# A change to a kernel

A Trainium2 kernel in raw Bass. Each change is traced through the code before it is run; then its result is given, and at the end why.

## The inputs

From the reference program:

~~~python
D_MODEL = 1024
BATCH = 1
SEQ = 512
DEPTH = 2
GRID_W = 64
CTX_LEN = 256
HEAD_DIM = 64
ROPE_THETA = 10000.0
EPS = 1e-6
Q_BLOCK = 128
NEG = -1e30
A_HEADS = 4
A_DQK = 64
A_DV = 2 * A_DQK
B_HEADS = 8
B_KV_HEADS = 2
B_DH = 64
WINDOW = 128
C_HEADS = 8
C_Q_RANK = 256
C_KV_RANK = 128
C_NOPE = 64
C_ROPE = 32
C_DV = 64
D_HEADS = 4
D_DK = 64
D_DV = 128
D_GATE_RANK = 16
D_GATE_TAU = 16.0
D_CHUNK = 64
P_HEADS = 8
P_NKEYS = 128
P_EXPERTS = P_NKEYS * P_NKEYS
P_DKEY = 256
P_TOPK = 16
P_TOK_BLOCK = 128
EVEN_SIZES = (A_HEADS * 2 * A_DQK, A_HEADS * 2 * A_DQK, A_HEADS * A_DV,
              B_HEADS * B_DH, B_KV_HEADS * B_DH, B_KV_HEADS * B_DH)
ODD_SIZES = (C_Q_RANK, C_KV_RANK, C_ROPE,
             D_HEADS * D_DK, D_HEADS * D_DK, D_HEADS * D_DV, D_GATE_RANK, D_GATE_RANK, D_HEADS * D_DV)
EVEN_IN = sum(EVEN_SIZES)
ODD_IN = sum(ODD_SIZES)
kernel_name = "hybrid_diffusion_diffattn_swa_mla_gla_peer"
F32 = jnp.float32
~~~

The reference program's inputs, by name, type and shape:

~~~text
x: float32 [1, 512, 1024]
c: float32 [1, 1024]
ctx: float32 [1, 256, 1024]
c_ctx: float32 [1024]
w_mod: float32 [2, 1024, 6144]
b_mod: float32 [2, 6144]
norm1: float32 [2, 1024]
norm2: float32 [2, 1024]
e_w_in: float32 [1, 1024, 2304]
e_w_out: float32 [1, 1024, 1024]
a_qn: float32 [1, 64]
a_kn: float32 [1, 64]
a_lq1: float32 [1, 64]
a_lk1: float32 [1, 64]
a_lq2: float32 [1, 64]
a_lk2: float32 [1, 64]
a_gn: float32 [1, 128]
b_qn: float32 [1, 64]
b_kn: float32 [1, 64]
b_sink: float32 [1, 8]
o_w_in: float32 [1, 1024, 1984]
o_w_out: float32 [1, 1024, 1024]
c_gq: float32 [1, 256]
c_gkv: float32 [1, 128]
c_wq_up: float32 [1, 256, 768]
c_wkv_up: float32 [1, 128, 1024]
c_qn: float32 [1, 96]
c_kn: float32 [1, 96]
d_wg_f: float32 [1, 16, 256]
d_bg_f: float32 [1, 256]
d_wg_b: float32 [1, 16, 256]
d_bg_b: float32 [1, 256]
d_gn: float32 [1, 128]
p_wq: float32 [2, 1024, 2048]
p_keys: float32 [2, 8, 2, 128, 128]
p_u: float32 [2, 16384, 1024]
p_v: float32 [2, 16384, 1024]
~~~

## The kernel

This version passes the check below. Parts that the changes do not touch are left out, as marked.

~~~python
from contextlib import ExitStack, contextmanager
import numpy as np
import concourse.bass as bass
from concourse import mybir
P = 128
D = 1024
KC = D // P
CTX, SEQ = 256, 512
CT, XT = CTX // P, SEQ // P
NT = CT + XT
TOK = NT * P
BANK = 512
# ... lines 13 to 16 left out
A_HEADS, A_DQK, A_DV = 4, 64, 128
B_HEADS, B_KV, B_DH = 8, 2, 64
# ... lines 19 to 22 left out
C_HEADS, C_NOPE, C_ROPE, C_DV = 8, 64, 32, 64
C_DQ = C_NOPE + C_ROPE
SOON = 2
G_HEADS, G_DK, G_DV, G_CHUNK, G_RANK, G_TAU = 4, 64, 128, 64, 16, 16.0
CQ, CKV, KPE, DQ, DK, DV, GF, DR = 0, 256, 384, 416, 672, 928, 1440, 1472
ODD_IN = 1984
PH, NK, TOPK = 8, 128, 16
SLOTS = PH * TOPK
# ... lines 31 to 48 left out
class Stage:
    def __init__(self, nc, name):
        self.nc, self.name, self.ctx = nc, name, ExitStack()
        self.used = []
# ... lines 53 to 55 left out
        for sem in self.used:
            self.nc.sync.sem_clear(sem)
        return self.ctx.__exit__(*err)
    def sb(self, name, shape, dt=F32):
        return self.ctx.enter_context(self.nc.sbuf_tensor(f"{self.name}_{name}", shape, dt))
    def sem(self, name):
        self.used.append(self.ctx.enter_context(self.nc.semaphore(f"{self.name}_{name}")))
        return self.used[-1]
    def pool_dma_sems(self, m, name, n):
        return [m.ctx.enter_context(self.nc.semaphore(f"{self.name}_{name}{i}")) for i in range(n)]
    def sems(self, name, n):
        return [self.sem(f"{name}{i}") for i in range(n)]
class Table:
    def __init__(self):
        self.items = {}
    def put(self, slot, item):
        self.items.setdefault(slot, []).append(item)
    def __call__(self, slot):
        return self.items.get(slot, ())
class Modulation:
    COLS = 4
    def __init__(self, m, a, s, layer, groups, ring, banks):
        self.m, self.a, self.layer, self.groups, self.ring, self.banks = m, a, layer, groups, ring, banks
        self.pieces = KC * len(groups)
        self.w = s.sb("mod_w", [P, ring, self.COLS * BANK])
        self.bias, self.row = s.sb("mod_bias", [P, 2, BANK]), s.sb("mod_row", [P, 2, BANK])
        self.loaded, self.used = s.sems("mod_loaded", ring), s.sem("mod_used")
        self.bias_loaded = s.sems("mod_bias_loaded", 2)
        self.row_ready, self.stored = s.sem("row_ready"), s.pool_dma_sems(m, "mod_stored", 2)
    def chunk(self, g, j):
        c = self.groups[g] * self.COLS + j
        return slice(32 * j, 32 * j + 2), slice(c * BANK, (c + 1) * BANK)
    def load(self, sp, n):
        g, k, q = n // KC, n % KC, n % self.ring
        if n >= self.ring:
            sp.wait_ge(self.used, n - self.ring + 1)
        sp.dma_start(self.w[:, q], self.a["w_mod"][self.layer, self.groups[g], k]).then_inc(self.loaded[q], 16)
        if k == 0:
            if g >= 2:
                sp.wait_ge(self.row_ready, self.COLS * (g - 1))
            for j in range(self.COLS):
                part, cols = self.chunk(g, j)
                sp.dma_start(self.bias[part, g % 2], self.a["b_mod"][self.layer:self.layer + 1, cols].broadcast_to([2, BANK]))\
                    .then_inc(self.bias_loaded[g % 2], 16)
    def sync(self, sp):
        for n in range(self.pieces):
            self.load(sp, n)
# ... lines 103 to 112 stand in the diff
        dve.wait_ge(self.used, KC * (g + 1))
        dve.wait_ge(self.bias_loaded[g % 2], 16 * self.COLS * (g // 2 + 1))
        if g >= 2:
# ... lines 116 to 122 stand in the diff
            queue.wait_ge(self.row_ready, self.COLS * (g + 1))
            for j in range(self.COLS):
                part, cols = self.chunk(g, j)
# ... lines 126 to 131 stand in the diff
        den = s.sb("den", [P, 2, KC])
        c_loaded, exp_done, silu_done = s.sem("c_loaded"), s.sem("exp_done"), s.sem("silu_done")
        mods = Modulation(m, a, s, 0, [0], KC, (0, 1))
# ... lines 135 to 137 left out
        with nc.Block() as block:
            @block.sync
            def _(sp):
                sp.dma_start(craw[:, 0, :], a["c"].rearrange("o (p k) -> p (o k)", k=KC)).then_inc(c_loaded, 16)
                sp.dma_start(craw[:, 1, :], a["c_ctx"].rearrange("(p k) -> p k", k=KC)).then_inc(c_loaded, 16)
                mods.sync(sp)
            @block.scalar
            def _(act):
# ... lines 146 to 152 left out
                act.dma_start(m.R[:, 0:CT, :], a["ctx"].rearrange("b (t p) d -> p (b t) d", p=P)).then_inc(streams_loaded, 16)
                act.dma_start(m.R[:, CT:NT, :], a["x"].rearrange("b (t p) d -> p (b t) d", p=P)).then_inc(streams_loaded, 16)
                act.dma_start(m.ident[:, :], a["ident"]).then_inc(streams_loaded, 16)
# ... lines 156 to 160 left out
            def _(pe):
                pe.wait_ge(silu_done, 1)
                for n in range(mods.pieces):
                    mods.tensor(pe, n)
# ... lines 165 to 170 stand in the diff
                dve.reciprocal(den[:, :, :], den[:, :, :])
                dve.drain()
                dve.tensor_tensor(m.csil[:, :, 2:4].rearrange("p k s -> p s k"), craw[:, :, :], den[:, :, :],
# ... lines 174 to 188 left out
            def _(pool):
                mods.store(pool)
class NormVectors:
    def __init__(self, m, a, s, layer, sub, gain_name, streams):
        self.m, self.a, self.layer, self.gain_name, self.streams = m, a, layer, gain_name, streams
        self.shift_at, self.scale_at = 3 * sub * D, (3 * sub + 1) * D
        self.gain, self.loaded = s.sb("gain", [P, D]), s.sem("vectors_loaded")
        self.scale = {st: s.sb(f"scale{st}", [P, D]) for st in streams}
        self.shift = {st: s.sb(f"shift{st}", [P, D]) for st in streams}
        self.all_loaded = 16 * (1 + 2 * len(streams))
    def load(self, sp):
        sp.dma_start(self.gain[:, :], rows(self.a[self.gain_name][self.layer:self.layer + 1, :])).then_inc(self.loaded, 16)
        for st in self.streams:
            for dst, at in ((self.scale[st], self.scale_at), (self.shift[st], self.shift_at)):
                sp.dma_start(dst[:, :], rows(self.m.mods[self.layer, st:st + 1, at:at + D])).then_inc(self.loaded, 16)
# ... lines 204 to 208 left out
        turned, copied, scaled, kept = s.sem("turned"), s.sem("copied"), s.sem("scaled"), s.sem("kept")
        with nc.Block() as block:
            @block.sync
            def _(sp):
                if prefetch:
                    prefetch(sp)
                if keep is not None:
                    sp.wait_ge(scaled, 1)
                    sp.dma_start(keep, scale[0][0:1, :]).then_inc(kept, 16)
                    sp.wait_ge(kept, 16)
# ... lines 219 to 248 left out
            def _(pe):
                for n, t in enumerate(tiles):
                    pe.wait_ge(h_ready, n + 1)
                    if n >= 2:
                        pe.wait_ge(copied, n - 1)
                    for k in range(KC):
                        tr = pe.transpose(m.ps[:, 2 * (n % 2) + k // 4, (k % 4) * P:(k % 4 + 1) * P],
                                          h_of(t)[:, k * P:(k + 1) * P], m.ident[:, :])
                    tr.then_inc(turned, 1)
class ProjectWeights:
    def __init__(self, nc, m, s, weight, chunk, gate=None):
        self.weight, self.chunk, self.gate = weight, chunk, gate
        self.pairs = weight.shape[1] // chunk // 2
        self.w = s.sb("w", [P, 2, KC, chunk])
        self.loaded = s.sems("loaded", 2)
        if gate is not None:
            self.g, self.g_loaded = s.sb("g", [P, 2, D]), s.sem("g_loaded")
    def load(self, sp, q, i):
        sp.dma_start(self.w[:, q], self.weight[:, ds((i * 2 + q) * self.chunk, self.chunk)]
                     .rearrange("(k p) n -> p k n", p=P)).then_inc(self.loaded[q], 16)
# ... lines 269 to 274 left out
def project(nc, m, name, pre, tiles, out=None, landed=None):
    pairs, chunk, gate, w, loaded = pre.pairs, pre.chunk, pre.gate, pre.w, pre.loaded
    n_t = len(tiles)
    body = 2 * n_t
    with Stage(nc, name) as s:
        used = s.sems("used", 2)
# ... lines 281 to 285 left out
        with nc.Block() as block:
            @block.sync
            def _(sp):
                for i in range(1, pairs):
                    for q in range(2):
                        sp.wait_ge(used[q], i)
                        pre.load(sp, q, i)
                if landed is not None:
                    sp.wait_ge(*landed)
# ... lines 295 to 310 left out
                def evict(eng, copy, parity):
                    with repeat(eng, pairs) as i:
                        for c in range(parity, body, 2):
                            q, t, b, use = c // n_t, tiles[c % n_t], c % 4, c // 4
                            eng.wait_ge(done[b], i * (body // 4) + use + 1)
                            copy(out[:, t, ds((i * 2 + q) * chunk, chunk)], m.ps[:, b, 0:chunk]).then_inc(free[b], 1)
                @block.scalar
                def _(act):
                    evict(act, act.copy, 0)
                @block.vector
                def _(dve):
                    evict(dve, dve.tensor_copy, 1)
            else:
# ... lines 324 to 337 left out
                def _(pool):
                    for c in range(body):
                        q, t = c // n_t, tiles[c % n_t]
                        cols = slice(q * chunk, (q + 1) * chunk)
                        pool.wait_ge(scaled, c + 1)
                        pool.tensor_tensor(m.R[:, t, cols], m.R[:, t, cols], tmp[:, c % 2, :], ALU.add)\
                            .then_inc(added, 1)
Q0, K0, V0 = 0, 1024, 1664
KA, KB, VA, VB = 0, 512, 640, 1152
KV_W = 1280
def q_of(m, t):
    return m.Qc[:, t, :] if t < CT else m.R[:, t, :]
class InWeights:
    def __init__(self, m, a, s):
        self.m, self.src = m, a["e_w_in"]
        self.w = s.sb("w", [P, 2, 2, KC, BANK // 2])
        self.loaded = s.sems("loaded", 2)
    ORDER = (2, 0, 1, 3, 4)
    def load(self, sp, n):
        for half in range(2):
            c = 2 * self.ORDER[n] + half
            if c < EVEN_IN // 256:
                sp.dma_start(self.w[:, n % 2, half].rearrange("p k n -> p (k n)"), self.src[c]).then_inc(self.loaded[n % 2], 16)
# ... lines 361 to 367 stand in the diff
    units = [(n, t) for n in range(len(ORDER)) for t in range(NT)]
# ... lines 369 to 374 stand in the diff
        if c < 2:
            return q_of(m, t)[:, c * BANK:(c + 1) * BANK]
        return m.KV[:, t, (c - 2) * BANK:min((c - 1) * BANK, KV_W)]
# ... lines 378 to 383 stand in the diff
        near, far = s.sb("near", [P, 2, 8, HD]), s.sb("far", [P, 2, 8, HD])
        tables_loaded, used = s.sem("tables_loaded"), s.sem("used")
        done, free = s.sem("done"), s.sems("free", 4)
        squared, summed, rooted = s.sem("squared"), s.sem("summed"), s.sem("rooted")
        scaled, near_ready, rotated, copied = s.sem("scaled"), s.sem("near_ready"), s.sem("rotated"), s.sem("copied")
        def pairs(x, which):
            return x.rearrange("p g (f two) -> p g f two", two=2)[:, :, :, which]
        def heads(x, u):
            return x[:, 0:groups(u) * HD].rearrange("p (g d) -> p g d", d=HD)
        roped = [u for u in range(N_NORM) if units[u][1] >= CT]
        with nc.Block() as block:
            @block.sync
            def _(sp):
# ... lines 397 to 400 left out
                done_loads = 0
# ... lines 402 to 408 stand in the diff
            def _(pe):
                for u, (n, t) in enumerate(units):
                    halves = 1 if ORDER[n] == 4 else 2
                    if t == 0:
                        pe.wait_ge(pre.loaded[n % 2], 16 * (2 * (n // 2) + halves))
                    if u >= 4:
                        pe.wait_ge(free[u % 4], u // 4)
                    for k in range(KC):
                        mm = pe.matmul(m.ps[:, u % 4, 0:halves * 256], m.hT[:, k, t * P:(t + 1) * P],
                                       pre.w[:, n % 2, 0:halves, k, :], start=(k == 0), stop=(k == KC - 1))
                    mm.then_inc(done, 1)
                    if t == NT - 1:
                        pe.drain()
# ... lines 422 to 427 stand in the diff
                    act.wait_ge(done, u + 1)
# ... lines 429 to 436 left out
                def values(u):
                    n, t = units[u]
                    act.wait_ge(done, u + 1)
                    if ORDER[n] == 3:
# ... lines 441 to 447 stand in the diff
                        root(u - 1)
# ... lines 449 to 451 left out
            def _(dve):
                def total(u):
# ... lines 454 to 456 left out
                    dve.tensor_reduce(ss[:, u % 2, 0:groups(u)], heads(sq[:, u % 2], u), AX.X, ALU.add).then_inc(summed, 1)
# ... lines 458 to 485 left out
                for u in range(N_NORM + 1):
                    if u < N_NORM:
                        total(u)
                    if u:
                        dve.drain()
# ... lines 491 to 500 stand in the diff
                for i, u in enumerate(roped):
# ... lines 502 to 505 left out
                    pool.tensor_tensor(near[:, u % 2, 0:g, :], heads(dst(u), u),
# ... lines 507 to 537 stand in the diff
        self.top, self.bias, self.den, self.rec, self.sunk = (
            s.sb(x, [P, 2, 2]) for x in ("top", "bias", "den", "rec", "sunk"))
        self.scored, self.biased, self.exped, self.mixed = (s.sem(x) for x in ("scored", "biased", "exped", "mixed"))
        self.turned, self.copied, self.valued, self.taken = (s.sem(x) for x in ("turned", "copied", "valued", "taken"))
# ... lines 542 to 545 left out
        self.at = {name: Table() for name in names}
        self.rounds, self.first_round, self.mixes, mixes = [], [], [], 0
        self.end = []
        for n, (t, i) in enumerate(units):
            b, a_head = begin[n], i < A_HEADS
            parts = [(0 if a_head else c, j) for c in range(1 if a_head else 2) for j in range(len(self.blocks(n)))]
# ... lines 552 to 587 left out
        parts = [(c, *run) for c in range(2) for run in self.runs(n, c)]
        banks = [{(p[0] * self.width + p[1]) // BANK for p in parts if p[0] == c} for c in range(2)]
# ... lines 590 to 594 left out
        m, KV = self.m, self.m.KV
# ... lines 596 to 682 left out
    def scalar(self, act, slot):
# ... lines 684 to 690 left out
        for n in self.at["exp"](slot):
# ... lines 692 to 694 left out
            if n:
                act.wait_ge(self.turned, self.first_round[n])
# ... lines 697 to 701 left out
            if i >= A_HEADS:
                for c in range(2):
                    h = i - A_HEADS + 4 * c
                    e = act.activation(self.sunk[:, n % 2, c:c + 1], m.sink[:, h:h + 1], ACT.Exp, bias=self.bias[:, n % 2, c:c + 1])
# ... lines 706 to 712 stand in the diff
                                   st.sb("probs", [P, 2, CT * P]), st.sb("probsT", [P, 2, BANK]), CT * P, 2 + t, 1, 4 + 2 * t, 5 + 2 * t))
        slots = heads[1].end[-1] + 1
        steps = [slots * n // mods.pieces for n in range(mods.pieces)]
        with nc.Block() as block:
            @block.sync
            def _(sp):
# ... lines 719 to 732 stand in the diff
                            mods.vector(dve, g)
                    for h in heads:
# ... lines 735 to 738 left out
            @block.gpsimd
            def _(pool):
# ... lines 741 to 747 stand in the diff
    QW, KVW, GW, HN = C_HEADS * C_DQ, C_HEADS * (C_NOPE + C_DV), 2 * G_HEADS * G_DK, C_HEADS
    with Stage(nc, "lt") as s:
# ... lines 750 to 760 left out
        cleared, loaded, vec_loaded, ms_cleared, ms_rooted, lat_scaled = (s.sem(x) for x in (
            "cleared", "loaded", "vec_loaded", "ms_cleared", "ms_rooted", "lat_scaled"))
        turned, lat_ready, kv_upped, q_upped, gates_taken = (s.sem(x) for x in (
# ... lines 764 to 793 left out
                def turn(t):
                    pe.wait_ge(lat_scaled, t + 1)
                    if t:
                        pe.wait_ge(lat_ready, t)
                    cols = [(CKV, P), (GF, 2 * G_RANK)] + ([(CQ, P), (CQ + P, P)] if t >= CT else [])
                    for n, (c, w) in enumerate(cols):
                        tr = pe.transpose(m.ps[0:w, 0, n * P:(n + 1) * P], m.Z[:, t, c:c + w], m.ident[:, :])
                    tr.then_inc(turned, 1)
# ... lines 802 to 967 left out
        self.top, self.bias, self.den, self.rec = (s.sb(x, [P, 2]) for x in ("top", "bias", "den", "rec"))
        (self.turned, self.copied, self.scored, self.biased, self.exped, self.normed, self.valued, self.taken) = (
            s.sem(x) for x in ("turned", "copied", "scored", "biased", "exped", "normed", "valued", "taken"))
# ... lines 971 to 975 left out
        self.at = {name: Table() for name in ("prepare", "k_copy", "score", "find", "exp", "norm", "turn", "copy", "value", "take")}
        put = lambda name, slot, item: self.at[name].put(slot, item)
# ... lines 978 to 1068 left out
class LinearUnits:
# ... lines 1070 to 1076 left out
        self.qT, self.kT = s.sb("qT", [P, 4, XT * P]), s.sb("kT", [P, 4, XT * P])
# ... lines 1078 to 1082 left out
        self.bank = bank
# ... lines 1084 to 1088 left out
        self.at = {name: Table() for name in ("gate", "silu", "sums", "exps", "scale", "turn", "copy", "kv", "update", "product",
                                              "mask", "output", "out_take", "root", "finish")}
        put = lambda name, slot, item: self.at[name].put(slot, item)
# ... lines 1092 to 1129 left out
        A, B, C, _ = self.banks()
# ... lines 1131 to 1201 left out
        for _ in self.at["gate"](slot):
# ... lines 1203 to 1245 left out
        for _ in self.at["finish"](slot):
# ... lines 1247 to 1254 left out
    def scalar(self, act, slot):
        m = self.m
        A, B, C, _ = self.banks()
# ... lines 1258 to 1283 left out
        for _ in self.at["root"](slot):
# ... lines 1285 to 1293 left out
            def _(sp):
                linear.sync(sp)
            @block.tensor
            def _(pe):
                for slot in range(slots):
                    latent.tensor(pe, slot)
                    linear.tensor(pe, slot)
            @block.vector
            def _(dve):
                for slot in range(slots):
                    latent.vector(dve, slot)
                    linear.vector(dve, slot)
            @block.scalar
            def _(act):
                for slot in range(slots):
                    linear.scalar(act, slot)
                    latent.scalar(act, slot)
# ... lines 1311 to 1329 left out
def expert_numbers(dve, m, layer, t, best, pos, at_, iota, hot, posf, part, partf, num, shift, total, shifted, chosen, exped):
# ... lines 1331 to 1351 left out
    dve.tensor_scalar(m.expert[:, t % 2, :], num[:, 0, :], float(layer * NK * NK), None, ALU.add).then_inc(chosen, 1)
    dve.wait_ge(exped, 1)
    dve.tensor_reduce(total, shift, AX.X, ALU.add)
    dve.drain()
    dve.reciprocal(total, total)
# ... lines 1357 to 1363 stand in the diff
                            bass.IndirectOffsetOnAxis(ap=m.expert[:, t % 2, slot % SLOTS:slot % SLOTS + 1], axis=0),
                            ).then_inc(m.landed[r], 16)
def first_choice(nc, m, a, layer, tiles, stream, w_out, first, src_of, h_of, grouped=False):
    NH, RING = 2 * PH, 4
    NU = 2 * NH
    HTURN, EXP_AT = 8, 26
    keep = m.n2_scale[layer]
# ... lines 1371 to 1378 stand in the diff
        sc, rest = s.sb("sc", [P, NH, NK]), s.sb("rest", [P, 4, NK])
        cand, left = s.sb("cand", [P, 2, TOPK * TOPK]), s.sb("left", [P, 2, TOPK * TOPK])
        posf, shift, total = s.sb("posf", [P, NH, TOPK]), s.sb("shift", [P, PH, TOPK]), s.sb("total", [P, PH])
        part, partf, num = s.sb("part", [P, 2, SLOTS], U32), s.sb("partf", [P, 2, SLOTS]), s.sb("num", [P, 2, SLOTS])
# ... lines 1383 to 1386 left out
        o_loaded, q_loaded = s.sems("o_loaded", KC), s.sems("q_loaded", RING)
# ... lines 1388 to 1392 left out
        def cols(n):
# ... lines 1394 to 1400 stand in the diff
                for k in range(KC):
                    sp.dma_start(w_o[:, k, :], w_out[k * P:(k + 1) * P, :]).then_inc(o_loaded[k], 16)
                sp.dma_start(gate[:, :], rows(mods[stream:stream + 1, 2 * D:3 * D])).then_inc(gate_loaded, 16)
                sp.dma_start(gain[:, :], rows(a["norm2"][layer:layer + 1, :])).then_inc(vec_loaded, 16)
                sp.dma_start(scale[:, :], rows(mods[stream:stream + 1, 4 * D:5 * D])).then_inc(vec_loaded, 16)
                sp.dma_start(shift_row[:, :], rows(mods[stream:stream + 1, 3 * D:4 * D])).then_inc(vec_loaded, 16)
# ... lines 1407 to 1417 left out
            def _(pool):
                pool.wait_ge(out_done, 4)
                pool.wait_ge(chosen, 1)
                for slot in range(EARLY):
                    gather(pool, m, a, slot, 0)
            @block.tensor
            def _(pe):
                def turn(n):
                    if grouped:
                        pe.wait_ge(o_ready, n + 1)
                    for k in range(first, KC):
                        tr = pe.transpose(m.ps[:, 2 * n + k // 4, (k % 4) * P:(k % 4 + 1) * P],
                                          src_of(tiles[n])[:, k * P:(k + 1) * P], m.ident[:, :])
                    tr.then_inc(o_turned, 1)
# ... lines 1432 to 1444 left out
                def hturn(n):
                    pe.wait_ge(h_ready, n + 1)
                    for k in range(KC):
                        tr = pe.transpose(m.ps[:, 2 * n + k // 4, (k % 4) * P:(k % 4 + 1) * P],
                                          h_of(tiles[n])[:, k * P:(k + 1) * P], m.ident[:, :])
                    tr.then_inc(h_turned, 1)
                def query(u):
                    pe.wait_ge(q_loaded[u % RING], 16 * (u // RING + 1))
                    if u % NH == 0:
                        pe.wait_ge(h_copied, u // NH + 1)
# ... lines 1455 to 1461 stand in the diff
                    pe.wait_ge(qT_ready, u + 1)
                    if u < 2:
# ... lines 1464 to 1470 stand in the diff
                for n in range(2):
# ... lines 1472 to 1579 left out
    NH = 2 * PH
    def __init__(self, m, a, s, layer, groups, outs, out_slots, begin, pace, turned_of, q_banks, score_banks, place=None):
        NH = self.NH
        self.place = place
        self.m, self.a, self.layer, self.groups, self.outs = m, a, layer, groups, outs
# ... lines 1585 to 1589 left out
        self.qT = s.sb("qT", [P, 2, self.widest * P])
        if place is None:
            self.staged = s.sb("late", [P, 2, self.widest, P])
        self.loaded, self.used = s.sems("w_loaded", 3), s.sem("w_used")
        self.q_done, self.qT_ready, self.late_ready = s.sem("q_done"), s.sem("qT_ready"), s.sem("late_ready")
        self.stored = s.sems("late_stored", 2)
        self.at = {name: Table() for name in ("load", "query", "query_copy", "score", "score_copy", "store")}
        self.copied = {}
# ... lines 1598 to 1631 left out
    def load(self, sp, v):
        b, k = self.buffer[v], v % (self.outs + self.NH)
        if v >= 3:
            sp.wait_ge(self.used, v - 2)
        if k < self.outs:
            src = self.a["e_w_out_tiles"][k] if self.layer == 0 else self.a["o_w_out"][0][k * P:(k + 1) * P, :]
            sp.dma_start(self.bufs[b][:, 0:KC * P], src).then_inc(self.loaded[b], 16)
        else:
            sp.dma_start(self.bufs[b], self.a["p_wqk"][self.layer, k - self.outs]).then_inc(self.loaded[b], 16)
# ... lines 1641 to 1707 left out
    def vector(self, dve, slot):
        pass
# ... lines 1710 to 1713 left out
        self.first = [sum(len(g) for g in groups[:n]) for n in range(len(groups) + 1)]
# ... lines 1715 to 1718 left out
        self.hT = m.hT[:, :, 0:W * P]
# ... lines 1720 to 1723 left out
        self.at = {name: Table() for name in ("gn_root", "gn_scale", "o_turn", "o_copy", "g1_load", "x_load", "n2_load", "out", "out_take",
                                              "n2_square", "n2_scale", "n2_shift", "h_turn", "h_copy")}
        units = [(CT + x, i) for x in range(XT) for i in range(2 * A_HEADS)]
        self.heads = HeadUnits(m, s, units, begin, s.sb("probs", [P, 2, NT * P]), s.sb("probsT", [P, 2, BANK]), NT * P, 2, 3, 5, 6)
        put = lambda name, slot, item: self.at[name].put(slot, item)
# ... lines 1729 to 1818 left out
        if slot in self.late_at:
# ... lines 1820 to 1884 left out
    CHUNKS, COLS = 8, ODD_IN // 8
# ... lines 1886 to 1889 left out
        n, cols = len(tiles), self.COLS
        kv = m.KV[:, :, :].rearrange("p t d -> p (t d)")
        self.hT = kv[:, 0:n * D].rearrange("p (x k c) -> p x k c", k=KC, c=P)
        at = n * D
# ... lines 1894 to 1904 left out
        self.loaded, self.stored = s.sems("front_loaded", 2), s.sems("front_stored", 2)
        self.at = {name: Table() for name in ("vec", "square", "scale", "norm", "shift", "turn", "turned", "load", "unit",
                                              "take", "store")}
        for v, slot in enumerate(self.VEC_AT):
            self.at["vec"].put(slot, v)
        for x, slot in enumerate(self.NORM_AT):
# ... lines 1911 to 1927 left out
    def load(self, sp, c):
        sp.dma_start(self.w[c % 2], self.a["o_w_in_tiles"][c]).then_inc(self.loaded[c % 2], 16)
# ... lines 1930 to 1963 left out
        for c, x, part in self.at["unit"](slot):
# ... lines 1965 to 2015 left out
    def __init__(self, m, a, s, added, place):
        n = 2 * A_HEADS
        begin = [9 * k for k in range(n)] + [73 + 10 * k for k in range(3 * n)]
        self.mixer = LatentMixer(m, a, s, place, [[0], [1], [2, 3]], begin, [79, 202, 337], [4.4, 4.4, 4.4])
        self.front = NextFront(m, a, self.mixer, added, [0, 1, 2, 3], s)
        self.late = self.mixer.late
# ... lines 2022 to 2028 left out
    def tensor(self, pe, slot):
        self.mixer.tensor(pe, slot)
        self.front.tensor(pe, slot)
    def vector(self, dve, slot):
        self.mixer.vector(dve, slot)
        self.front.vector(dve, slot)
    def scalar(self, act, slot):
        self.mixer.scalar(act, slot)
        self.front.scalar(act, slot)
# ... lines 2038 to 2042 left out
        self.top, self.bias, self.den, self.rec, self.rms = (s.sb(x, [P, 2]) for x in ("top", "bias", "den", "rec", "rms"))
# ... lines 2044 to 2049 left out
        spare = m.K[:, :, :].rearrange("p t d -> p (t d)")
        self.hT = spare[:, 0:2 * D].rearrange("p (k c) -> p k c", c=2 * P)
# ... lines 2052 to 2058 left out
        self.at = {name: Table() for name in names}
        put = lambda name, slot, item: self.at[name].put(slot, item)
# ... lines 2061 to 2102 left out
        for _ in self.at["scales"](slot):
# ... lines 2104 to 2265 left out
    NH = 2 * PH
    RING = m.ring.shape[1]
    NQ = NH // 4
    with Stage(nc, f"ex{layer}") as s, Stage(nc, f"bs{layer}") as side:
        ring, landed = m.ring, m.landed
# ... lines 2271 to 2277 left out
        summed, mix_taken, added, stored = s.sem("summed"), s.sem("mix_taken"), s.sem("added"), s.sem("stored")
# ... lines 2279 to 2337 left out
            def _(pool):
                for slot in range(EARLY, T * SLOTS):
                    t, n = slot // SLOTS, slot % SLOTS
                    if n == 0:
                        pool.wait_ge(chosen, t)
                    if slot >= RING:
                        pool.wait_ge(spent, slot - RING + 1)
                    pool.sem_inc(claimed, 1)
                    gather(pool, m, a, slot, t)
# ... lines 2347 to 2487 left out
def program(nc, a, out):
    with ExitStack() as ctx:
# ... lines 2490 to 2495 left out
        m.R = ctx.enter_context(nc.sbuf_tensor("R", [P, NT, D], F32))
        m.ident = ctx.enter_context(nc.sbuf_tensor("ident_sb", [P, P], F32))
        m.eps = ctx.enter_context(nc.sbuf_tensor("eps", [P, 1], F32))
        m.csil = ctx.enter_context(nc.sbuf_tensor("csil", [P, KC, 6], F32))
# ... lines 2500 to 2502 left out
        m.neg_sink = ctx.enter_context(nc.sbuf_tensor("neg_sink", [P, B_HEADS], F32))
# ... lines 2504 to 2506 left out
        m.best = ctx.enter_context(nc.sbuf_tensor("best", [P, PH, TOPK], F32))
        m.at = ctx.enter_context(nc.sbuf_tensor("at", [P, PH, TOPK], U32))
        m.expert = ctx.enter_context(nc.sbuf_tensor("expert", [P, 2, SLOTS], U32))
# ... lines 2510 to 2515 stand in the diff
        start(nc, m, a)
        def later_scores(layer):
            both = m.R[:, 0:CT, :] if layer else m.Qc[:, :, :]
            return both.rearrange("p t d -> p (t d)").rearrange("p (h k) -> p h k", k=NK)
        m.later_scores = later_scores
        with (nc.sbuf_tensor("KV", [P, NT, KV_W], F32) as m.KV, nc.sbuf_tensor("H0", [P, 3, D], F32) as m.H,
# ... lines 2522 to 2536 stand in the diff
                first_choice(nc, m, a, 0, CTILES, 1, a["e_w_out"], 0, lambda t: m.Qc[:, t, :], lambda t: m.H[:, t, :], True)
                run_experts(nc, m, a, 0, range(NT), False, lambda s, added, place: BesideFirst(m, a, s, added, place),
                            lambda t: m.H[:, t % 3, :], 1, 2)
        with (nc.sbuf_tensor("H", [P, XT, D], F32) as m.H, nc.sbuf_tensor("V", [P, NT, C_HEADS * C_DV], F32) as m.V,
              nc.sbuf_tensor("K", [P, NT, C_HEADS * C_DQ], F32) as m.K, nc.sbuf_tensor("Qb", [P, 2, C_HEADS * C_DQ], F32) as m.Qb):
            h_of = lambda t: m.H[:, t - CT, :]
            with nc.sbuf_tensor("hT1", [P, KC, 2 * P], F32) as m.hT:
                with nc.sbuf_tensor("Z1", [P, NT, ODD_IN], F32) as m.Z:
                    with Stage(nc, "win1") as s:
                        m.h0 = 4
                        pre = ProjectWeights(nc, m, s, a["o_w_in"][0], ODD_IN // 4)
# ... lines 2548 to 2557 left out
                    with (nc.sbuf_tensor("LG", [P, NT, 2 * G_HEADS * G_DK], F32) as m.LG,
                          nc.sbuf_tensor("Qa", [P, SOON, C_HEADS * C_DQ], F32) as m.Qa):
# ... lines 2560 to 2567 left out
                with nc.sbuf_tensor("ring1", [P, 8, 2 * D], F32) as m.ring:
                    m.landed = [ctx.enter_context(nc.semaphore(f"landed1_{r}")) for r in range(8)]
                    first_choice(nc, m, a, 1, SOON_TILES, 0, a["o_w_out"][0], C_HEADS * C_DV // P, h_of, h_of)
                    run_experts(nc, m, a, 1, XTILES, True, lambda s, added, place: LatentPair(m, a, s), h_of, 1, 2)
def kernel(**inputs):
# ... lines 2573 to 2580 left out
    L, NH = p_wq.shape[0], 2 * PH
# ... lines 2582 to 2601 left out
~~~

## The check

Each version is built for the chip and then run in the instruction-level simulator with its race detector on. The run must end, and the outputs must be finite and agree with the reference within bounds. A version can fail by a data race, a semaphore race, a deadlock, NaN or inf, wrong values, a read of memory that it has not written, or a refusal by the build. The simulator fills memory that was never written with NaN and refuses most reads of bytes that still belong to an earlier tile.

## Change 1, to the kernel above

~~~diff
--- before.py
+++ after.py
@@ -103,10 +103,10 @@
     def tensor(self, pe, n):
         g, k, q = n // KC, n % KC, n % self.ring
         pe.wait_ge(self.loaded[q], 16 * (n // self.ring + 1))
-        if k == 0 and g >= 2:
-            pe.wait_ge(self.row_ready, self.COLS * (g - 1))
+        if k == 0 and g >= len(self.banks):
+            pe.wait_ge(self.row_ready, self.COLS * (g - len(self.banks) + 1))
         for j in range(self.COLS):
-            mm = pe.matmul(self.m.ps[32 * j:32 * j + 2, self.banks[g % 2], :], self.m.csil[:, k, 2:4],
+            mm = pe.matmul(self.m.ps[32 * j:32 * j + 2, self.banks[g % len(self.banks)], :], self.m.csil[:, k, 2:4],
                            self.w[:, q, j * BANK:(j + 1) * BANK], start=(k == 0), stop=(k == KC - 1))
         mm.then_inc(self.used, 1)
     def vector(self, dve, g):
@@ -116,7 +116,7 @@
             dve.wait_ge(self.stored[g % 2], 16 * self.COLS * (g // 2))
         for j in range(self.COLS):
             part, _ = self.chunk(g, j)
-            dve.tensor_tensor(self.row[part, g % 2], self.m.ps[part, self.banks[g % 2], :], self.bias[part, g % 2], ALU.add)\
+            dve.tensor_tensor(self.row[part, g % 2], self.m.ps[part, self.banks[g % len(self.banks)], :], self.bias[part, g % 2], ALU.add)\
                 .then_inc(self.row_ready, 1)
     def store(self, queue):
         for g in range(len(self.groups)):
@@ -126,6 +126,55 @@
                 queue.dma_start(self.m.mods[self.layer][:, cols], self.row[part, g % 2]).then_inc(self.stored[g % 2], 16)
         for q in range(min(2, len(self.groups))):
             queue.wait_ge(self.stored[q], 16 * self.COLS * ((len(self.groups) - q + 1) // 2))
+class ModulationSums:
+    COLS = 4
+    def __init__(self, m, a, s, name, layer, group, w, acc, bank):
+        self.m, self.a, self.layer, self.group, self.acc, self.bank = m, a, layer, group, acc, bank
+        self.w, self.row = w, s.sb(f"{name}_row", [P, BANK])
+        self.loaded, self.used, self.bias_loaded, self.reduced, self.row_ready = (s.sem(f"{name}_{x}") for x in (
+            "loaded", "used", "bias_loaded", "reduced", "row_ready"))
+        self.stored = s.pool_dma_sems(m, f"{name}_stored", 1)[0]
+    def chunk(self, j):
+        c = self.group * self.COLS + j
+        return slice(32 * j, 32 * j + 2), slice(c * BANK, (c + 1) * BANK)
+    def load(self, queue, k):
+        if k:
+            queue.wait_ge(self.used, 2 * k)
+        queue.dma_start(self.w, self.a["w_mod"][self.layer, self.group, k]).then_inc(self.loaded, 16)
+        if k == 0:
+            for j in range(self.COLS):
+                part, cols = self.chunk(j)
+                queue.dma_start(self.row[part, :], self.a["b_mod"][self.layer:self.layer + 1, cols].broadcast_to([2, BANK]))\
+                    .then_inc(self.bias_loaded, 16)
+    def add(self, eng, k, stream):
+        coef, acc = self.m.csil[:, k, 2 + stream:3 + stream], self.acc[stream]
+        eng.wait_ge(self.loaded, 16 * (k + 1))
+        if k == 0:
+            add = eng.tensor_scalar(acc, self.w, coef, None, ALU.mult)
+        else:
+            add = eng.scalar_tensor_tensor(out=acc, in0=self.w, scalar=coef, in1=acc, op0=ALU.mult, op1=ALU.add)
+        add.then_inc(self.used, 1)
+        eng.drain()
+    def reduce(self, pe):
+        pe.wait_ge(self.used, 2 * KC)
+        for stream in range(2):
+            for j in range(self.COLS):
+                part, _ = self.chunk(j)
+                mm = pe.matmul(self.m.ps[part, self.bank, :], self.m.sel[:, 2 * stream:2 * stream + 2],
+                               self.acc[stream][:, j * BANK:(j + 1) * BANK], start=(stream == 0), stop=(stream == 1))
+        mm.then_inc(self.reduced, 1)
+    def vector(self, dve):
+        dve.wait_ge(self.reduced, 1)
+        dve.wait_ge(self.bias_loaded, 16 * self.COLS)
+        for j in range(self.COLS):
+            part, _ = self.chunk(j)
+            dve.tensor_tensor(self.row[part, :], self.m.ps[part, self.bank, :], self.row[part, :], ALU.add).then_inc(self.row_ready, 1)
+    def store(self, queue):
+        queue.wait_ge(self.row_ready, self.COLS)
+        for j in range(self.COLS):
+            part, cols = self.chunk(j)
+            queue.dma_start(self.m.mods[self.layer][:, cols], self.row[part, :]).then_inc(self.stored, 16)
+        queue.wait_ge(self.stored, 16 * self.COLS)
 def start(nc, m, a):
     with Stage(nc, "mod") as s:
         craw = s.sb("craw", [P, 2, KC])
@@ -165,6 +214,9 @@
             @block.vector
             def _(dve):
                 dve.memset(m.csil[:, :, :], 0.0)
+                dve.memset(m.sel[:, :], 0.0)
+                dve.drain()
+                dve.memset(m.sel[:, 0:4:3], 1.0)
                 dve.wait_ge(exp_done, 1)
                 dve.tensor_scalar(den[:, :, :], den[:, :, :], 1.0, None, ALU.add)
                 dve.drain()
@@ -361,7 +413,7 @@
     def prefetch(self, sp):
         for n in range(2):
             self.load(sp, n)
-def project_heads(nc, m, a, pre, mods):
+def project_heads(nc, m, a, pre, mods, spare):
     ORDER = pre.ORDER
     HD = A_DQK
     gain_of = {0: "a_qn", 1: "b_qn", 2: "a_kn", 3: "b_kn"}
@@ -369,6 +421,7 @@
     NU = len(units)
     N_NORM = 4 * NT
     MOD_AT = NU - mods.pieces
+    SUM_AT, SUM_GAP = 2, 3
     def dst(u):
         n, t = units[u]
         c = ORDER[n]
@@ -378,6 +431,7 @@
     def groups(u):
         return 2 if ORDER[units[u][0]] == 3 else 8
     with Stage(nc, "ph0") as s:
+        on_dve = ModulationSums(m, a, s, "dve", 0, 2, spare[:, 2, :], [spare[:, n, :] for n in range(2)], 5)
         sq, ss = s.sb("sq", [P, 2, BANK]), s.sb("ss", [P, 2, 8])
         gains = s.sb("gains", [P, 4, HD])
         cos, sin = s.sb("cos", [P, XT, HD]), s.sb("sin", [P, XT, HD])
@@ -402,7 +456,7 @@
                 for n in range(2, len(ORDER)):
                     sp.wait_ge(used, n - 1)
                     pre.load(sp, n)
-                    while done_loads < mods.pieces and (done_loads < 6 * n - 8 or n == len(ORDER) - 1):
+                    while done_loads < mods.pieces and (done_loads < 3 * n - 4 or n == len(ORDER) - 1):
                         mods.load(sp, done_loads)
                         done_loads += 1
             @block.tensor
@@ -422,6 +476,7 @@
                         pe.sem_inc(used, 1)
                     if MOD_AT <= u < MOD_AT + mods.pieces:
                         mods.tensor(pe, u - MOD_AT)
+                on_dve.reduce(pe)
             @block.scalar
             def _(act):
                 def square(u):
@@ -441,7 +496,10 @@
                         act.copy(dst(u)[:, 2 * HD:BANK], m.ps[:, u % 4, 2 * HD:BANK]).then_inc(copied, 1)
                     else:
                         act.copy(dst(u), m.ps[:, u % 4, 0:256]).then_inc(free[u % 4], 1)
+                on_dve.load(act, 0)
                 for u in range(NU):
+                    if u > SUM_AT and (u - SUM_AT) % SUM_GAP == 2 and (u - SUM_AT) // SUM_GAP + 1 < KC:
+                        on_dve.load(act, (u - SUM_AT) // SUM_GAP + 1)
                     if u < N_NORM:
                         square(u)
                     if 1 <= u <= N_NORM:
@@ -491,10 +549,14 @@
                         scale(u - 1)
                     if u >= 2:
                         rotate(u - 2)
+                    if u >= SUM_AT and (u - SUM_AT) % SUM_GAP == 0 and (u - SUM_AT) // SUM_GAP < KC:
+                        for stream in range(2):
+                            on_dve.add(dve, (u - SUM_AT) // SUM_GAP, stream)
                 dve.drain()
                 rotate(N_NORM - 1)
                 for g in range(len(mods.groups)):
                     mods.vector(dve, g)
+                on_dve.vector(dve)
             @block.gpsimd
             def _(pool):
                 pool.wait_ge(tables_loaded, 96)
@@ -507,31 +569,45 @@
                                        cos[:, units[u][1] - CT, :].unsqueeze(1).broadcast_to([P, g, HD]), ALU.mult)\
                         .then_inc(near_ready, 1)
                 mods.store(pool)
-def turn_heads(nc, m):
-    parts = [(m.KV[:, t, KA:KA + 512], 4) for t in range(NT)] + [(m.KV[:, t, KB:KB + P], 1) for t in range(NT)] \
-        + [(q_of(m, t)[:, c * BANK:(c + 1) * BANK], 4) for t in range(NT) for c in range(2)]
-    with Stage(nc, "tq") as s:
-        turned, copied = s.sem("turned"), s.sems("copied", 2)
-        with nc.Block() as block:
-            @block.tensor
-            def _(pe):
-                for n, (x, blocks) in enumerate(parts):
-                    if n >= 8:
-                        pe.wait_ge(copied[n % 2], n // 2 - 3)
-                    for j in range(blocks):
-                        tr = pe.transpose(m.ps[:, n % 8, j * P:(j + 1) * P], x[:, j * P:(j + 1) * P], m.ident[:, :])
-                    tr.then_inc(turned, 1)
-            def evict(eng, copy, parity):
-                for n in range(parity, len(parts), 2):
-                    x, blocks = parts[n]
-                    eng.wait_ge(turned, n + 1)
-                    copy(x, m.ps[:, n % 8, 0:blocks * P]).then_inc(copied[parity], 1)
-            @block.scalar
-            def _(act):
-                evict(act, act.copy, 0)
-            @block.vector
-            def _(dve):
-                evict(dve, dve.tensor_copy, 1)
+                on_dve.store(pool)
+class Turns:
+    def __init__(self, m, s, bank):
+        self.m, self.bank = m, bank
+        heads = lambda t: [(m.KV[:, t, KA:KA + 512], 4), (m.KV[:, t, KB:KB + P], 1)] \
+            + [(q_of(m, t)[:, c * BANK:(c + 1) * BANK], 4) for c in range(2)]
+        self.first = [part for t in range(CT) for part in heads(t)]
+        self.rest = [part for t in range(CT, NT) for part in heads(t)]
+        self.turned, self.copied = s.sem("part_turned"), s.sems("part_copied", 2)
+        self.rest_turned, self.rest_copied = s.sem("rest_turned"), s.sem("rest_copied")
+        self.at = {"turn": Table(), "copy": Table()}
+        for n in range(len(self.rest)):
+            self.at["turn"].put(3 + 6 * n, n)
+            self.at["copy"].put(5 + 6 * n, n)
+    def turn(self, pe, part, bank):
+        x, blocks = part
+        for j in range(blocks):
+            tr = pe.transpose(self.m.ps[:, bank, j * P:(j + 1) * P], x[:, j * P:(j + 1) * P], self.m.ident[:, :])
+        return tr
+    def begin_tensor(self, pe):
+        for n, part in enumerate(self.first):
+            self.turn(pe, part, n).then_inc(self.turned, 1)
+        for q in range(2):
+            pe.wait_ge(self.copied[q], len(self.first) // 2)
+    def begin_copy(self, eng, copy, parity):
+        for n in range(parity, len(self.first), 2):
+            x, blocks = self.first[n]
+            eng.wait_ge(self.turned, n + 1)
+            copy(x, self.m.ps[:, n, 0:blocks * P]).then_inc(self.copied[parity], 1)
+    def tensor(self, pe, slot):
+        for n in self.at["turn"](slot):
+            if n:
+                pe.wait_ge(self.rest_copied, n)
+            self.turn(pe, self.rest[n], self.bank).then_inc(self.rest_turned, 1)
+    def scalar(self, act, slot):
+        for n in self.at["copy"](slot):
+            x, blocks = self.rest[n]
+            act.wait_ge(self.rest_turned, n + 1)
+            act.copy(x, self.m.ps[:, self.bank, 0:blocks * P]).then_inc(self.rest_copied, 1)
 class HeadUnits:
     def __init__(self, m, s, units, begin, probs, probsT, width, s_bank, s_banks, t_bank, o_bank):
         self.m, self.units, self.probs, self.probsT = m, units, probs, probsT
@@ -706,7 +782,7 @@
             e.then_inc(self.exped, 1)
 def context_attention(nc, m, a):
     with Stage(nc, "ca") as s, Stage(nc, "ca0") as s0, Stage(nc, "ca1") as s1:
-        mods = Modulation(m, a, s, 1, [0, 1, 2], 8, (0, 1))
+        mods, turns = Modulation(m, a, s, 1, [0, 1, 2], 8, (0,)), Turns(m, s, 1)
         heads = []
         for t, st in enumerate((s0, s1)):
             heads.append(HeadUnits(m, st, [(t, i) for i in range(2 * A_HEADS)], [12 * n + 6 * t for n in range(2 * A_HEADS)],
@@ -719,14 +795,17 @@
                 mods.sync(sp)
             @block.tensor
             def _(pe):
+                turns.begin_tensor(pe)
                 for slot in range(slots):
                     for n in range(mods.pieces):
                         if steps[n] == slot:
                             mods.tensor(pe, n)
+                    turns.tensor(pe, slot)
                     for h in heads:
                         h.tensor(pe, slot)
             @block.vector
             def _(dve):
+                turns.begin_copy(dve, dve.tensor_copy, 1)
                 for slot in range(slots):
                     for g in range(len(mods.groups)):
                         if steps[KC * g + KC - 1] + 3 == slot:
@@ -741,7 +820,9 @@
                 mods.store(pool)
             @block.scalar
             def _(act):
+                turns.begin_copy(act, act.copy, 0)
                 for slot in range(slots):
+                    turns.scalar(act, slot)
                     for h in heads:
                         h.scalar(act, slot)
 def latents(nc, m, a, soft, silu):
@@ -1357,7 +1438,7 @@
     dve.drain()
     dve.tensor_tensor(m.gates[:, t % 2, :].rearrange("p (h k) -> p h k", k=TOPK), shift,
                       total.unsqueeze(2).broadcast_to([P, PH, TOPK]), ALU.mult)
-EARLY = 4
+EARLY = 6
 def gather(pool, m, a, slot, t):
     r = slot % m.ring.shape[1]
     pool.indirect_dma_start(m.ring[:, r, :], None, a["p_uv"],
@@ -1371,8 +1452,9 @@
     mods, part_k = m.mods[layer], slice(first // 4, KC // 4)
     later = m.later_scores(layer)
     with Stage(nc, f"fc{layer}") as s:
-        w_o = m.ring[:, 0:EARLY, :].rearrange("p r d -> p (r d)").rearrange("p (k d) -> p k d", d=D)
-        w_q = m.ring[:, EARLY:, :].rearrange("p r d -> p (r d)")[:, 0:RING * (KC + 1) * P].rearrange("p (r d) -> p r d", r=RING)
+        w_o = m.ring[:, 0:KC // 2, :].rearrange("p r d -> p (r d)").rearrange("p (k d) -> p k d", d=D)
+        behind = m.ring[:, EARLY:, :].rearrange("p r d -> p (r d)")
+        w_q = [behind[:, r * (KC + 1) * P:(r + 1) * (KC + 1) * P] for r in range(RING - 1)] + [s.sb("w_q", [P, (KC + 1) * P])]
         gate, gain, scale, shift_row = (s.sb(x, [P, D]) for x in ("gate", "gain", "scale", "shift_row"))
         other = s.sb("other", [1, D]) if stream else None
         sq, ss, qT = s.sb("sq", [P, D]), s.sb("ss", [P, 2]), s.sb("qT", [P, 2, P])
@@ -1394,7 +1476,7 @@
             t = tiles[n] - m.h0
             return slice(t * P, (t + 1) * P)
         def load_q(sp, u):
-            sp.dma_start(w_q[:, u % RING, :], a["p_wqk"][layer, u % NH]).then_inc(q_loaded[u % RING], 16)
+            sp.dma_start(w_q[u % RING][:, :], a["p_wqk"][layer, u % NH]).then_inc(q_loaded[u % RING], 16)
         with nc.Block() as block:
             @block.sync
             def _(sp):
@@ -1455,7 +1537,7 @@
                     if u >= 2:
                         pe.wait_ge(qT_ready, u - 1)
                     for k in range(KC):
-                        mm = pe.matmul(m.ps[:, 4 + u % 2, 0:P], w_q[:, u % RING, k * P:(k + 1) * P], m.hT[:, k, cols(u // NH)],
+                        mm = pe.matmul(m.ps[:, 4 + u % 2, 0:P], w_q[u % RING][:, k * P:(k + 1) * P], m.hT[:, k, cols(u // NH)],
                                        start=(k == 0), stop=(k == KC - 1))
                     mm.then_inc(q_done, 1)
                 def score(u):
@@ -1464,7 +1546,7 @@
                         pe.wait_ge(out_taken, 3)
                     else:
                         pe.wait_ge(taken, u - 1)
-                    pe.matmul(m.ps[:, 6 + u % 2, 0:P], qT[:, u % 2, :], w_q[:, u % RING, KC * P:(KC + 1) * P],
+                    pe.matmul(m.ps[:, 6 + u % 2, 0:P], qT[:, u % 2, :], w_q[u % RING][:, KC * P:(KC + 1) * P],
                               start=True, stop=True).then_inc(scored, 1)
                 for n in range(2):
                     turn(n)
@@ -2510,6 +2592,7 @@
         m.gates = ctx.enter_context(nc.sbuf_tensor("gates", [P, 2, SLOTS], F32))
         m.iota = ctx.enter_context(nc.sbuf_tensor("iota_sb", [P, TOPK], F32))
         m.gain_gn = ctx.enter_context(nc.sbuf_tensor("gain_gn", [P, A_DV], F32))
+        m.sel = ctx.enter_context(nc.sbuf_tensor("sel", [P, 4], F32))
         m.out = out
         CTILES, XTILES = range(CT), range(CT, NT)
         m.h0 = 0
@@ -2522,15 +2605,14 @@
               nc.sbuf_tensor("Qc", [P, CT, D], F32) as m.Qc):
             with nc.sbuf_tensor("hT0", [P, KC, TOK], F32) as m.hT:
                 with nc.sbuf_tensor("Hn", [P, NT, D], F32) as Hn, Stage(nc, "win0") as s:
-                    pre, mods = InWeights(m, a, s), Modulation(m, a, s, 0, [1, 2], 2, (4, 5))
+                    pre, mods = InWeights(m, a, s), Modulation(m, a, s, 0, [1], 2, (4,))
                     with Stage(nc, "v00") as sv:
                         vec = NormVectors(m, a, sv, 0, 0, "norm1", (0, 1))
                         def prefetch(sp):
                             vec.load(sp)
                             pre.prefetch(sp)
                         modulated_norm(nc, m, "n00", vec, range(NT), lambda t: Hn[:, t, :], prefetch)
-                    project_heads(nc, m, a, pre, mods)
-                turn_heads(nc, m)
+                    project_heads(nc, m, a, pre, mods, Hn[:, :, :].rearrange("p t d -> p (t d)").rearrange("p (n c) -> p n c", c=4 * BANK))
                 context_attention(nc, m, a)
             with nc.sbuf_tensor("hTc", [P, KC, CT * P], F32) as m.hT, nc.sbuf_tensor("ring0", [P, 8, 2 * D], F32) as m.ring:
                 m.landed = [ctx.enter_context(nc.semaphore(f"landed0_{r}")) for r in range(8)]
~~~

### Trace

1. The diff, hunk by hunk:
   - `Modulation`: bank choice and the `row_ready` wait now follow `len(self.banks)`.
   - New class `ModulationSums`: weight and accumulator views, a `row`, five semaphores, one pool DMA semaphore, one bank.
   - `start`: two memsets of `m.sel`.
   - `project_heads`: a `spare` argument, `on_dve` on bank 5, and SP's mod-load quota from `6 * n - 8` to `3 * n - 4`. `on_dve` work is added on PE, ACT, DVE and Pool.
   - `turn_heads` is replaced by `Turns`, used in `context_attention` on bank 1; its mods use bank 0 only.
   - `EARLY` goes 4 to 6; `w_q` becomes a list with one new 4608-byte tile.
   - `program`: `m.sel` allocated; layer 0 mods become groups `[1]`, ring 2, banks `(4,)`.

2. `Modulation` with one bank. In `context_attention`, PE at k=0, g=1 waits `row_ready >= 4 * (1 - 1 + 1) = 4`; at g=2 it waits 8. These are the four adds of group g-1 that read bank 0, so the bank is free before the restart. With two banks the formula gives `COLS * (g - 1)`, as before. DVE drains group g at slot `steps[8g+7] + 3`. With a last slot near 105, `steps[7]` is about 30 and `steps[8]` about 35, so DVE slot 33 comes before PE slot 35. The exact `slots` depends on `end`, whose lines are left out.

3. `m.sel`. Zero, drain, then ones at `0:4:3`, that is columns 0 and 3. Stream 0 takes columns 0:2 = [1, 0] and stream 1 takes 2:4 = [0, 1], so row 0 gets the partition sum of acc 0 and row 1 that of acc 1. The `start=(stream == 0)` matmul of each j covers its own quadrant 32j, so no group clears another's bits: the Trainium skill's PSUM page gives the zero region as bank × quadrants. The values are right.

4. `on_dve` buffers. Hn holds 6 × 1024 = 6144 floats = 3 × 2048, so `spare` has exactly three rows: acc 0, acc 1 and w. Hn's last use is in `modulated_norm`, an earlier block. Each `add` is followed by `eng.drain()`, so the read of acc at k+1 follows its write at k. Load k waits `used >= 2 * k`, which is both adds of k-1, before it overwrites w.

5. Does `on_dve` block ACT against DVE? ACT issues load k at u = 3k+1 (4, 7, ..., 22). DVE adds k at u = 2+3k (2, 5, ..., 23). ACT at u=4 needs DVE iteration 2, which needs ACT only up to iteration 2. At u=22 load 7 needs DVE iteration 20. The gap is constant, so this pair does not cycle.

6. SP's quota against PE's schedule. `units` has 5 × 6 = 30 entries, `NU` = 30 and `mods.pieces` = 8 × 1 = 8, so `MOD_AT` = 22. PE runs `mods.tensor` piece 0 at the end of u=22, piece 1 at u=23 and piece 2 at u=24. The ring is 2, so `load(sp, n)` with n >= 2 waits `self.used >= n - 1`.

7. SP's loop run by hand:
   - n=2: waits the local `used` for 1, loads weights 2, bound 3·2-4 = 2, so mod loads 0 and 1 are issued with no ring wait.
   - n=3: waits the local `used` for 2, loads weights 3, bound 5, so mod loads 2, 3 and 4. Load 2 waits mods `used >= 1` (u=22), load 3 waits `>= 2` (u=23), load 4 waits `>= 3` (u=24).
   - n=4: only now waits the local `used` for 3 and calls `pre.load(sp, 4)`.

8. Can PE reach piece 2 at u=24? Unit 24 is n=4, t=0. `ORDER[4] == 4` gives `halves` = 1, and PE waits `pre.loaded[0]` for 16 × (2 × 2 + 1) = 80. Buffer 0 receives 32 from load 0 (in the prefetch) and 32 from load 2, which is 64. The missing 16 come from `pre.load(sp, 4)`: c=8 is below 2304/256 = 9, and c=9 is skipped. That load sits behind mod load 4 in SP's program. PE's `mods.tensor(pe, 2)` stands after unit 24's matmuls in the same iteration.

9. Could another source break the cycle? `mods.used` is incremented only by `mods.tensor`, once per piece, and holds 2 after u=23. `pre.load` is called only in `prefetch` (0, 1) and in this loop. Lines 397 to 400 lie before `done_loads = 0`; load 4 placed there would write `w[:, 0]` before unit 5 had used load 0. The cycle is therefore SP waiting for piece 2, PE waiting for load 4's 16, and load 4 queued after SP's wait. The old numbers support the reading: with 16 pieces, `MOD_AT` = 14 and bound 10 at n=3, load 9 waited for `used >= 8`, met by piece 7 at u=21, before unit 24.

10. `Turns`. `begin_tensor` fills banks 0 to 7 and PE then waits 4 on each `copied`, so every bank is evacuated before mods, turns or heads write. Later turns stay on bank 1, mods on 0 and heads on 2 to 7, and each turn n waits `rest_copied >= n`. Slots 3+6n reach 93. The in-place copy follows `rest_turned`, so the transposes have read x first. This closes.

11. `first_choice`. `w_o` needs 8 × 1024 floats, which is ring slots 0 to 3. Slots 6 and 7 give 4096 floats, and three `w_q` buffers take 3456. The early gathers write slots 0 to 5: 0 to 3 after `out_done` 4, with 4 and 5 held by nothing printed. This holds.

12. Space in `ph0`. The printed tensors (R, KV, H0, Qc, hT0, Hn, weights, mod tiles, heads' temporaries, the new 2048-byte row) come to about 200 KB in decimal, plus about 4.4 KB of persistent tiles. The limit is about 212,800 bytes, so no refusal shows.

13. Weighing. Values, banks and views close. The SP–PE cycle of steps 7 to 9 does not depend on timing, since its waits are fixed by program order, and it comes in layer 0's head projection before the later stages. The forecast is that PE stalls at unit 24 for ever, with SP held in mod load 4.

Verdict before the run: it deadlocks (chance of passing: 3 in 100).

### Result

The version deadlocked.

~~~text
DeadlockException: Deadlock detected!
simulate(): machine quiescent with 11 timeline(s) still parked — deadlock:
  Core 0: PE waits for SP, SP waits for PE.
  The program has branches, so an instruction said to be still to come may never run.
  Core 0: PE is stuck at I-619 (EventSemaphore, just before kernel.py:471): win0_loaded0 (Sem121) is 64 and must be >= 80. SP I-375 (DMACopy, kernel.py:412) would add 16, but comes 1 instruction after I-373, where SP is stuck.
  Core 0: SP is stuck at I-373 (DMACopy, kernel.py:92): win0_mod_used (Sem125) is 2 and must be >= 3. PE I-632 (Matmult, kernel.py:109) would add 1, but comes 12 instructions after I-619, where PE is stuck; 5 more instructions would add to it.
  Core 0: PL is stuck at I-1345 (DMACopy, kernel.py:126): win0_row_ready (Sem128) is 0 and must be >= 4. DVE I-1285 (TensorTensor, kernel.py:119) would add 1, but comes 1 instruction after I-1284, where DVE is stuck; 3 more instructions would add to it.
  Core 0: ACT is stuck at I-866 
~~~

## Trying a fix

Steps 7 to 9 found it: `win0_loaded0` 64 of 80 on PE is weight load 4, and `win0_mod_used` 2 of 3 on SP is mod load 4. Bounding early mod loads by `mods.ring` puts no ring wait before the last weight load.

~~~diff
--- before.py
+++ after.py
@@ -457,5 +457,5 @@
                     sp.wait_ge(used, n - 1)
                     pre.load(sp, n)
-                    while done_loads < mods.pieces and (done_loads < 3 * n - 4 or n == len(ORDER) - 1):
+                    while done_loads < mods.pieces and (done_loads < mods.ring or n == len(ORDER) - 1):
                         mods.load(sp, done_loads)
                         done_loads += 1
~~~

SP now issues mod loads 0 and 1 at n=2 and none at n=3. Weight load 4 waits only for the local `used` of 3, which PE gives at unit 17, so unit 24 gets its 80. Mod loads 2 to 7 then follow pieces 0 to 5. Counts and space are unchanged. The remaining risk lies in later stages that the stall hid: `Turns`, the one-bank mods and `EARLY` 6, which rest partly on left-out lines. Chance of passing: 85 in 100.

The patched version passed the check.

The run confirms that the stall is gone and that the later stages pass; it was not run on a chip. The patch cures the fault: the weight load no longer stands behind a ring wait. It drops the quota that grew with n, but mod load 2 waits for the piece at unit 22 either way. `Turns` and `EARLY` 6 passed only with the rest, so neither is proven alone.

## Why change 1 failed

The rule comes from the code: the increment that a wait needs must not lie behind the other engine's stuck instruction. SP issues in program order, so a ring wait placed before a weight load delays that load as well. Before the change, the pieces began at unit 14, early enough to meet SP's last such wait. A chip would hang too, since the Trainium skill lists unsatisfiable semaphore waits as a hang cause and places a DMA's wait on the issuing sequencer.

The trace in hindsight. The forecast before the first run was right, and steps 6 to 9 decided it. The recount agrees on `NU` 30, `MOD_AT` 22, bounds 2 and 5, the 6144 floats of Hn, the 4608-byte tile and `Turns` slots up to 93. Step 2 rested on a guessed `slots` near 105, because the lines that fill `end` are left out, and step 11's gathers into slots 4 and 5 rested on what is printed. The patched version keeps those lines and passes, which settles both orders as to the check, though not the number 105. It also settles that the space of step 12 suffices, and the `ModulationSums` and `Turns` steps.

To carry over. When a change alters how many pieces a side stream has, recompute at which unit each piece runs and every load that one in-order queue issues between the main stream's loads. No ring wait ahead of a weight load may need a piece that the consumer runs only after using that weight.
